# A change to a kernel

A Trainium2 kernel in Tile. Each change is traced through the code before it is run; then its result is given, and at the end why.

## The inputs

From the reference program:

~~~python
D_MODEL = 2048
BATCH = 1
SEQ = 512
DEPTH = 1
CTX_LEN = 256
GRID_W = 64
D_MIX = D_MODEL
GLA_HEADS = 4
GLA_DK = 128
GLA_DV = 256
GLA_KW = GLA_HEADS * GLA_DK
GLA_VW = GLA_HEADS * GLA_DV
GATE_RANK = 16
GATE_NORM = 16.0
CHUNK = 64
CONV_W = D_MIX - GLA_VW
CONV_K = 3
FFN_HIDDEN = -(-8 * D_MODEL // (3 * 256)) * 256
IN_COLS = 2 * GLA_KW + 2 * GLA_VW + 2 * GATE_RANK + 3 * CONV_W
EPS = 1e-6
kernel_name = "hymba_style_gla_shortconv_flow_block"
_drawn_inputs = setup_inputs
def setup_inputs(seed: int = 0) -> dict:
    key = jax.random.key(seed)
    ks = jax.random.split(key, 24)
    nrm = lambda k, shape, s: jax.random.normal(k, shape, jnp.float32) * s
    D, L = D_MODEL, DEPTH
    return {
        "x": nrm(ks[0], (BATCH, SEQ, D), 1.0),
        "c": nrm(ks[1], (BATCH, D), 1.0),
        "ctx": nrm(ks[2], (BATCH, CTX_LEN, D), 1.0),
        "c_ctx": nrm(ks[3], (D,), 1.0),
        "w_mod": nrm(ks[4], (L, D, 6 * D), 0.5 * D ** -0.5),
        "b_mod": nrm(ks[5], (L, 6 * D), 0.01),
        "norm1_g": 1.0 + nrm(ks[6], (L, D), 0.05),
        "norm2_g": 1.0 + nrm(ks[7], (L, D), 0.05),
        "w_in": nrm(ks[8], (L, D, IN_COLS), D ** -0.5),
        "w_gate_f": nrm(ks[9], (L, GATE_RANK, GLA_KW), GATE_RANK ** -0.5),
        "b_gate_f": nrm(ks[10], (L, GLA_KW), 0.1),
        "w_gate_b": nrm(ks[11], (L, GATE_RANK, GLA_KW), GATE_RANK ** -0.5),
        "b_gate_b": nrm(ks[12], (L, GLA_KW), 0.1),
        "gla_norm_g": 1.0 + nrm(ks[13], (L, GLA_DV), 0.05),
        "conv_w": nrm(ks[14], (L, CONV_K, CONV_W), CONV_K ** -0.5),
        "w_out": nrm(ks[15], (L, D_MIX, D), D_MIX ** -0.5),
        "w_ffn_gate": nrm(ks[16], (L, D, FFN_HIDDEN), D ** -0.5),
        "w_ffn_up": nrm(ks[17], (L, D, FFN_HIDDEN), D ** -0.5),
        "w_ffn_down": nrm(ks[18], (L, FFN_HIDDEN, D), FFN_HIDDEN ** -0.5),
        "final_g": 1.0 + nrm(ks[19], (D,), 0.05),
    }
def setup_inputs(seed=0):
    import zlib
    import numpy as np
    out = dict(_drawn_inputs(seed))
    spreads = {}
    factors = {'ctx': 3.25,
     'c_ctx': 4.959,
     'b_mod': 3.826,
     'norm2_g': 3.762,
     'w_gate_f': 3.641,
     'b_gate_f': 8.0,
     'w_gate_b': 3.18,
     'b_gate_b': 8.0,
     'gla_norm_g': 7.403}
    for name, (base, spread) in spreads.items():
        noise = np.random.default_rng([zlib.crc32(name.encode()), seed]).standard_normal(out[name].shape)
        drawn = base * np.exp(spread * noise) if base else spread * noise
        out[name] = __import__('jax').numpy.asarray(drawn.astype(out[name].dtype))
    for name, factor in factors.items():
        out[name] = (out[name] * factor).astype(out[name].dtype)
    return out
~~~

## The kernel

This version passes the check below. Parts that the changes do not touch are left out, as marked.

~~~python
from contextlib import ExitStack
import concourse.bass as bass
import concourse.tile as tile
from concourse import mybir
from concourse._compat import with_exitstack
F32 = mybir.dt.float32
F32R = mybir.dt.float32r
U8 = mybir.dt.uint8
AF = mybir.ActivationFunctionType
ALU = mybir.AluOpType
P = 128
D = 2048
KD = D // P
SEQ = 512
CTX = 256
NX = SEQ // P
NCT = CTX // P
HEADS = 4
DK = 128
DV = 256
CHUNK = 64
GRID_W = 64
CONV_T = 8
FFN = 5632
HT = FFN // P
HALF = SEQ // 2
NB = 512
# ... lines 28 to 33 stand in the diff
C_G1, C_G2, C_BMOD, C_GLA, C_CONV = 0, 16, 32, 128, 130
NCOLS = 154
B_ID, B_ONE = range(2)
B_TRIF, B_TRIB, B_SUFF, B_SUFB, B_MF, B_MB, B_ONE16, B_SELX, B_SELC = range(9)
NID, NBLK = 2, 9
S_SEL, S_QUAD = 0, 2
NSM = 34
@with_exitstack
def tile_hybrid_block(
    ctx: ExitStack,
    tc: tile.TileContext,
    xT, cT, xr, ccol, crow, fgrow, cid, cst, sm, cols, gates,
    wsc, wsh, wm2, wk, wv, wl, wq, wg, wc, wo, wu, wd,
    out,
):
    nc = tc.nc
# ... lines 50 to 57 stand in the diff
        return xpool.tile([P, SEQ], dtype, tag="t", name="big")
    def bank(name="bank"):
        return pspool.tile([P, 512], F32, tag="g", name=name, bufs=5)
    def abank(name="abank"):
        return pspool.tile([P, 512], F32, tag="a", name=name, bufs=3)
    def banks6():
        return [abank("acc6") for _ in range(3)] + [bank("acc6") for _ in range(3)]
    def mm(o, l, r, start, stop):
        nc.tensor.matmul(o, l, r, start=start, stop=stop, skip_group_check=True)
    def mm3(o, l, r, start, stop):
        mm(o, l[1], r[0], start, False)
        mm(o, l[0], r[1], False, False)
        mm(o, l[0], r[0], False, stop)
    def sl(pair, *idx):
        return pair[0][idx], pair[1][idx]
    def split(hi, lo, src, eng=None):
        nc.scalar.copy(hi, src)
        (eng or nc.vector).tensor_tensor(lo, src, hi, op=ALU.subtract)
    def split_scaled(hi, lo, src, scale):
        nc.scalar.activation(hi, src, AF.Copy, scale=scale)
        nc.vector.scalar_tensor_tensor(lo, src, scale, hi.bitcast(F32), op0=ALU.mult, op1=ALU.subtract)
    def split_shifted(hi, lo, src, shift):
        nc.scalar.activation(hi, src, AF.Identity, bias=shift)
        nc.vector.scalar_tensor_tensor(lo, src, shift, hi.bitcast(F32), op0=ALU.add, op1=ALU.subtract)
    def load_raw(src):
        n = src.shape[-1]
        r = wpool.tile([P, 1024], F32, tag="raw", name="raw", bufs=4)
        nc.sync.dma_start(r[:, :n], src)
        return r[:, :n]
    def load_w(src, k, eng=None):
        r = load_raw(src)
        n = r.shape[-1]
        hi = wpool.tile([P, 1024], F32R, tag="whi", name="whi", bufs=3)
        lo = wpool.tile([P, 1024], F32R, tag="wlo", name="wlo", bufs=3)
        split(hi[:, :n], lo[:, :n], r, eng)
        return (hi[:, :n].rearrange("p (k n) -> p k n", k=k),
                lo[:, :n].rearrange("p (k n) -> p k n", k=k))
# ... lines 95 to 98 left out
    def rsqrt_of_sum(pool, s, scale, n):
        ms = pool.tile([P, n], F32, tag="rs_m", name="rs_m", bufs=2)
        t = pool.tile([P, n], F32, tag="rs_t", name="rs_t", bufs=2)
        r = pool.tile([P, n], F32, tag="rs_r", name="rs_r", bufs=2)
        nc.vector.tensor_scalar(ms, s, scale, EPS, op0=ALU.mult, op1=ALU.add)
        nc.scalar.activation(t, ms, AF.Sqrt)
        nc.vector.reciprocal(r, t)
        nc.vector.tensor_tensor(t, r, r, op=ALU.mult)
        nc.vector.tensor_tensor(t, t, ms, op=ALU.mult)
        nc.vector.tensor_scalar(t, t, -0.5, 1.5, op0=ALU.mult, op1=ALU.add)
        nc.vector.tensor_tensor(r, r, t, op=ALU.mult)
        return r
    def row_bcast(ps, pool, r):
        for tt in range(r.shape[-1]):
# ... lines 113 to 126 left out
    ident, ones, one16 = cidt[:, B_ID, :], cidt[:, B_ONE, :], cstt[:, B_ONE16, :]
    onecol = cidt[:, B_ONE, 0:1]
    selt = smt[:, S_SEL : S_SEL + 2]
    es_hc = ExitStack()
    hcpool = es_hc.enter_context(tc.tile_pool(name="hcpool", bufs=1, side="right"))
    ccolt = hcpool.tile([P, KD, 2], F32, name="ccolt")
    silsh = hcpool.tile([P, 2, KD, 32], F32, tag="lg", name="silsh")
    sil, shs = silsh[:, 0], silsh[:, 1]
    bsc1 = hcpool.tile([P, KD], F32, name="bsc1")
# ... lines 136 to 138 left out
    nc.scalar.activation(sil[:, 0, 2:4], sil[:, 0, 2:4], AF.Silu)
    nc.scalar.activation(sil[:, :, 0:2], ccolt, AF.Silu)
    def mod_cols(src, c0, n):
        pm = bank("pm")
        w = n * P
        nk = SEQ // w
        for k0 in range(0, KD, nk):
            r = big().rearrange("p (k n) -> p k n", n=w)
            nc.sync.dma_start(r, src[k0 : k0 + nk, :, c0 * P : c0 * P + w].rearrange("k p n -> p k n"))
            for kk in range(nk):
# ... lines 149 to 151 left out
        if src is wsc and c0 == 0:
            nc.sync.dma_start(smt, sm)
            nc.sync.dma_start(colt, cols)
            nc.vector.tensor_scalar(bsc1, colt[:, C_BMOD + KD : C_BMOD + 2 * KD], 1.0, None, op0=ALU.add)
            wk0.append(load_w(wk[0], 2))
        tm = hcpool.tile([P, 512], F32, tag="tm", name="tm", bufs=1)
        nc.scalar.copy(tm[:, :w], pm[:, :w])
        pc = bank("pc")
# ... lines 160 to 163 left out
    saccx, saccc = big(), big()[:, :CTX]
    sc_at, sc_n = {0: 1, 1: 1, 2: 2, 4: 2, 6: 2, 8: 2, 10: 2, 12: 2, 14: 2}, {}
    def scaled_chunk(i):
        if i in sc_at:
            pcs = mod_cols(wsc, i, sc_at[i])
            for c in range(sc_at[i]):
                gx = hcpool.tile([P, 2], F32, tag="gx", name="gx", bufs=4)
                nc.vector.tensor_scalar(gx, pcs[:, 2 * c : 2 * c + 2], bsc1[:, i + c : i + c + 1], col(C_G1 + i + c),
                                        op0=ALU.add, op1=ALU.mult)
                sc_n[i + c] = gx
        gx = sc_n[i]
        xt = big()
        nc.sync.dma_start(xt, xT[:, i, :])
        ct = big()[:, :CTX]
# ... lines 178 to 184 stand in the diff
            split_scaled(hi, lo, src, gx[:, q : q + 1])
            dst.append((hi, lo))
            if i == 0:
                nc.scalar.activation(acc, src, AF.Square)
            else:
                sq = hcpool.tile([P, n], F32, tag=f"sq{q}", name="sq", bufs=2)
                nc.scalar.activation(sq, src, AF.Square)
                nc.gpsimd.tensor_tensor(acc, acc, sq, op=ALU.add)
    accs = banks6()
    acck, accc = accs[:HEADS], accs[HEADS:]
    scaled_chunk(0)
    for i in range(KD):
        if i % 2 == 0:
            wkp = load_w(wk[i // 2], 2) if i else wk0[0]
        if i + 1 < KD:
            scaled_chunk(i + 1)
        for h in range(HEADS):
            mm3(acck[h], sl(wkp, ALL, i % 2, slice(h * P, h * P + P)), hx[i], i == 0, i == KD - 1)
        for tt in range(NCT):
            mm3(accc[tt], sl(hc[i], ALL, slice(tt * P, tt * P + P)), sl(wkp, ALL, i % 2), i == 0, i == KD - 1)
# ... lines 205 to 208 left out
        for tt in range(NX):
            nc.gpsimd.tensor_copy(maskt[:, d, tt * P : tt * P + P], cstt[:, B_MF + d, :])
    kT, kc = [], []
    for h in range(HEADS):
        kT.append(big())
        (nc.scalar.copy if h % 2 else nc.vector.tensor_copy)(kT[h], acck[h])
    for tt in range(NCT):
        kc.append(big())
        (nc.scalar.copy if tt % 2 else nc.vector.tensor_copy)(kc[tt], accc[tt])
    pss = bank("pss")
    for tt in range(NX):
        mm(pss[:, tt : tt + 1], tok(saccx, tt), onecol, tt == 0, True)
    for tt in range(NCT):
        mm(pss[:, NX + tt : NX + tt + 1], tok(saccc, tt), onecol, False, True)
    r6 = rsqrt_of_sum(hcpool, pss[:, : NX + NCT], 1.0 / D, NX + NCT)
    rbx, rbc = big(), big()[:, :CTX]
    for dst, r in ((rbx, r6[:, :NX]), (rbc, r6[:, NX:])):
        pr = bank("pr")
        row_bcast(pr, hcpool, r)
        nc.scalar.copy(dst, pr[:, : dst.shape[-1]])
    wlt = big()
    wl3 = wlt.rearrange("p (k n) -> p k n", n=32)
    vx = [[None, None] for _ in range(HEADS)]
    vc = [[None, None] for _ in range(NCT)]
# ... lines 233 to 245 left out
    def stat(i, tt):
        if tt < NX:
            return sl(hx[i], ALL, slice(tt * P, tt * P + P))
        return sl(hc[i], ALL, slice((tt - NX) * P, (tt - NX) * P + P))
# ... lines 250 to 252 left out
    def lf_finish(pl, a, n):
        t = hcpool.tile([P, SEQ], F32, tag="lfs", name="lfs", bufs=1)
        nc.scalar.copy(t[:, :n], pl[:, :n])
        ps = bank("ps")
        mm(ps[:32, :n], smt[:, S_QUAD : S_QUAD + 32], t[:, :n], True, True)
        nc.scalar.copy(lfT[:32, a : a + n], ps[:32, :n])
# ... lines 259 to 261 left out
    pl = bank("pl")
    for i in range(KD):
        if i % 2 == 0:
            wvp = load_w(wv[0, i // 2], 2)
        for tt in range(NX + NCT):
            mm3(accv[tt], stat(i, tt), sl(wvp, ALL, i % 2), i == 0, i == KD - 1)
        if i % 4 == 3:
            pcs = mod_cols(wsh, i - 3, 4)
            for c in range(4):
                nc.vector.tensor_scalar(shs[:, i - 3 + c, 0:2], pcs[:, 2 * c : 2 * c + 2], col(C_BMOD + i - 3 + c),
                                        None, op0=ALU.add)
# ... lines 273 to 276 left out
    for tt in range(NX):
        for hh in range(2):
            if tt % 2 == 0:
                vx[hh][tt // 2] = xpool.tile([P, 2, DV], F32, tag="t", name="vx")
            nc.scalar.activation(vx[hh][tt // 2][:, tt % 2, :], accv[tt][:, hh * DV : hh * DV + DV], AF.Copy,
                                 scale=r6[:, tt : tt + 1])
    for tt in range(NCT):
        vc[tt][0] = big()
        nc.vector.tensor_scalar(vc[tt][0], accv[NX + tt], r6[:, NX + tt : NX + tt + 1], None, op0=ALU.mult)
    for h in range(HEADS):
        nc.vector.tensor_tensor(kT[h], kT[h], rbx, op=ALU.mult)
    nc.sync.dma_start(cbc, crow.partition_broadcast(P))
    nc.scalar.activation(cbc, cbc, AF.Silu)
    nmod, owed = [0], [0.0]
    def mod_some(n, last):
        owed[0] += n
        while owed[0] >= 1 and nmod[0] < last:
            j = nmod[0]
            for hf in range(2):
                w = load_raw(wm2[j][:, hf * 1024 : hf * 1024 + 1024])
                nc.vector.tensor_tensor_reduce(
                    out=w, in0=w, in1=cbc[:, hf * 1024 : hf * 1024 + 1024], scale=1.0, scalar=0.0,
# ... lines 299 to 305 stand in the diff
    def shares(i):
        if i == 0:
            sh_t["pl"] = bank("pl")
        pl, j = sh_t["pl"], 32 * (i % 4)
        for part in range(2):
            mm(pl[j : j + 32, :CTX], wl3[:, i, :], hc[i][part].bitcast(F32), i < 4 and part == 0, i >= 12 and part == 1)
        if i % 8 == 0:
            sh_t["pb"] = bank("pb")
        pb = sh_t["pb"]
        w = load_raw((wk if i < 8 else wv[0])[i % 8]).rearrange("p (k n) -> p k n", k=2)
# ... lines 316 to 319 left out
        if i % 8 == 7:
            t = hcpool.tile([P, SEQ], F32, tag="lfs", name="bs", bufs=1)
            nc.scalar.copy(t, pb)
            pbc = bank("pbc")
            mm(pbc, cstt[:, B_SELC, :], t, True, True)
            if i < 8:
                for tt in range(NCT):
                    nc.vector.scalar_tensor_tensor(kc[tt], kc[tt], r6[:, NX + tt : NX + tt + 1], pbc,
                                                   op0=ALU.mult, op1=ALU.add)
                pbk = bank("pbk")
# ... lines 330 to 333 left out
                for h in range(HEADS):
                    nc.vector.tensor_scalar(kT[h], kT[h], bk[:, 2 * h : 2 * h + 1], None, op0=ALU.add)
            else:
                for tt in range(NCT):
                    nc.vector.tensor_tensor(vc[tt][0], vc[tt][0], pbc, op=ALU.add)
                pbx = bank("pbx")
                mm(pbx, cstt[:, B_SELX, :], t, True, True)
                for hh in range(2):
                    for t2 in range(2):
                        for u in range(2):
                            v = vx[hh][t2][:, u, :]
                            nc.vector.tensor_tensor(v, v, pbx[:, hh * DV : hh * DV + DV], op=ALU.add)
    sh_t = {}
    accv = banks6()
    for i in range(KD):
        if i % 2 == 0:
            wvp = load_w(wv[1, i // 2], 2)
        for tt in range(NX + NCT):
            mm3(accv[tt], stat(i, tt), sl(wvp, ALL, i % 2), i == 0, i == KD - 1)
        if i < 4:
            shift_chunk(KD - 4 + i)
        if i < 5:
            lf_part(pl, KD - 5 + i)
        elif i == 5:
            lf_finish(pl, 0, SEQ)
# ... lines 359 to 364 stand in the diff
                vx[2 + hh][tt // 2] = xpool.tile([P, 2, DV], F32, tag="t", name="vx")
            nc.scalar.copy(vx[2 + hh][tt // 2][:, tt % 2, :], accv[tt][:, hh * DV : hh * DV + DV])
    for tt in range(NCT):
        vc[tt][1] = big()
        nc.vector.tensor_copy(vc[tt][1], accv[NX + tt])
    lf_finish(sh_t["pl"], SEQ, CTX)
    def log_gates(pool, tag, pzs, las):
        t = pool.tile([P, 2, 512], F32, tag=tag, name="lg")
        for i in range(2):
            nc.scalar.activation(t[:, i, :], pzs[i], AF.Abs)
        nc.scalar.activation(t, t, AF.Exp, scale=-1.0)
        nc.scalar.activation(t, t, AF.Ln, bias=onecol)
        for i in range(2):
            nc.vector.scalar_tensor_tensor(las[i], pzs[i], 0.0, t[:, i, :], op0=ALU.min, op1=ALU.subtract)
    def proj_units(acc, wsrc, x, units=(0, 1), part=ALL):
        for n, u in enumerate(units):
            w = load_w(wsrc[u], 8)
            for k in range(8):
                mm3(acc[:, part], sl(w, ALL, k), sl(x[8 * u + k], ALL, part), n == 0 and k == 0, n == 1 and k == 7)
            yield
    S0 = []
    q_t = {}
    def do_q(h):
        acc = abank("acc")
        yield from proj_units(acc, wq[h], hx)
        q_t[h] = big()
        nc.scalar.activation(q_t[h], acc, AF.Copy, scale=QSCALE)
    def do_ctx():
        las, kds = [], [[], []]
        for d in range(2):
            pzs = [bank("pzs") for _ in range(NCT)]
            for tt in range(NCT):
                mm(pzs[tt], lfT[:, SEQ + tt * P : SEQ + tt * P + P], gatet[:, d, :], True, True)
            las.append([big() for _ in range(NCT)])
            log_gates(hcpool, "lg", pzs, las[d])
            yield
        for d in range(2):
            for tt in range(NCT):
                pz = bank("pz")
# ... lines 404 to 407 left out
                tag, bufs = (("sq0", 2), (("lfs", "tm")[tt], 1))[d]
                e = hcpool.tile([P, 512], F32, tag=tag, name="kdc", bufs=bufs)
                nc.scalar.activation(e, pz, AF.Exp)
                nc.vector.tensor_tensor(e, e, kc[tt], op=ALU.mult)
                kds[d].append(e)
            yield
        S0[:] = [xpool.tile([P, 2, DV], F32, tag="t", name="s0") for h in range(HEADS)]
# ... lines 415 to 426 left out
    def do_g(h):
        for vh in range(2):
            acc = abank("acc")
# ... lines 430 to 434 left out
        for _ in stages:
            next(fill, None)
            mod_some(MOD_STEP, 64)
        for _ in fill:
# ... lines 439 to 442 left out
    gp = es_g.enter_context(tc.tile_pool(name="gp", bufs=1, side="right"))
# ... lines 444 to 450 left out
        for tt in range(NX):
# ... lines 452 to 456 left out
    def do_gla(h):
        pk = bank("pk")
        for tt in range(NX):
# ... lines 460 to 502 left out
        for step in range(NX):
# ... lines 504 to 518 left out
            for d in range(2):
                mm(opart(tts[d]), tok(qe[d], tts[d]), smid[d], step == 0, False)
            yield
        for tt in range(NX):
            mm(opart(tt), tok(sc, tt), vpart(tt), False, tt % 2 == 1)
        on = gp.tile([P, NX, DV], F32, tag="on", name="on")
        ss = gp.tile([P, NX], F32, tag="ss", name="ss")
        for tt in range(NX):
            nc.scalar.activation(on[:, tt, :], opart(tt), AF.Square, accum_out=ss[:, tt : tt + 1])
        r = rsqrt_of_sum(gp, ss, 1.0 / DV, NX)
        for tt in range(NX):
            nc.scalar.activation(on[:, tt, :], opart(tt), AF.Copy, scale=r[:, tt : tt + 1])
        yield
        for vh in range(2):
            pt = bank("pt")
            for tt in range(NX):
                nc.tensor.transpose(tok(pt, tt), on[:, tt, vh * P : vh * P + P], ident)
            m = mix[2 * h + vh]
            nc.vector.scalar_tensor_tensor(m, pt, col(C_GLA + vh), m, op0=ALU.mult, op1=ALU.mult)
    def do_conv(c):
        acc = abank("acc")
        yield from proj_units(acc, wc[2, c], hx)
        xs = big()
        nc.scalar.copy(xs, acc)
        acc = abank("acc")
        yield from proj_units(acc, wc[1, c], hx)
        nc.vector.tensor_tensor(xs, xs, acc, op=ALU.mult)
        y = big()
        w = [col(C_CONV + j * CONV_T + c) for j in range(3)]
        nc.vector.tensor_scalar(y, xs, w[1], None, op0=ALU.mult)
        y3 = y.rearrange("p (r t) -> p r t", t=GRID_W)
        u3 = xs.rearrange("p (r t) -> p r t", t=GRID_W)
        nc.vector.scalar_tensor_tensor(y3[:, :, 1:], u3[:, :, :-1], w[0], y3[:, :, 1:], op0=ALU.mult, op1=ALU.add)
        nc.vector.scalar_tensor_tensor(y3[:, :, :-1], u3[:, :, 1:], w[2], y3[:, :, :-1], op0=ALU.mult, op1=ALU.add)
        acc = abank("acc")
        yield from proj_units(acc, wc[0, c], hx)
        nc.vector.tensor_tensor(y, y, acc, op=ALU.mult)
        mix[8 + c] = y
    weave(do_gates(), (None for g in (do_g(0), do_conv(0)) for _ in g))
    for h in range(HEADS):
        fill = [do_conv(c) for c in (2 * h, 2 * h + 1) if c]
        if h + 1 < HEADS:
            fill.insert(0, do_g(h + 1))
        if h + 2 < HEADS:
            fill.insert(0, do_q(h + 2))
        weave(do_gla(h), (None for g in fill for _ in g))
    mod_some(64, 64)
    mod_finish(0, 64)
    nc.vector.tensor_scalar(gsc2, modv[:, 32:48], 1.0, None, op0=ALU.add)
# ... lines 568 to 669 stand in the diff
        def added(name, tt0, c):
            def f(acc):
                for t in range(2):
                    nc.vector.tensor_tensor(s[name][t], s[name][t], acc[t], op=ALU.add)
                    take(tt0 + t, c, s[name][t], None)
            return f
        def direct(acc):
            for t in range(2):
                take(2 + t, 0, None, acc[t])
# ... lines 679 to 744 stand in the diff
                if kk:
                    nc.vector.tensor_scalar(dst[:, kk, :], src, gsc2[:, k : k + 1], modv[:, 16 + k : 17 + k],
                                            op0=ALU.mult, op1=ALU.add)
                else:
# ... lines 749 to 793 stand in the diff
        A = new_a(nk)
        pieces = []
        for u in range(nk // 2):
            ld = []
            for hf in range(2):
                for kh in range(2):
                    t = xpool.tile([P, 2, HALF], F32, tag="t", name="ar")
                    k = h0 + kh * nk + 2 * u
# ... lines 802 to 824 stand in the diff
                o = y[tt][d]
                x = big()
                nc.sync.dma_start(x, xnd[tt, :, d * NB : d * NB + NB])
                nc.vector.tensor_tensor(o, o, gt2b[d], op=ALU.mult)
# ... lines 829 to 847 stand in the diff
    i = np.arange(P)
    a, b = i[:, None], i[None, :]
    w = np.float32(1.0 / GATE_NORM)
    h = P // 2
    cid = np.zeros((P, NID, P), np.float32)
    cid[:, B_ID] = a == b
    cid[:, B_ONE] = 1.0
    blk = np.zeros((P, NBLK, P), np.float32)
# ... lines 856 to 871 left out
def _layout(np, inputs):
# ... lines 873 to 878 left out
    def blocks(w, k1, k2, cols):
        c1, w2, c2 = cols
        cut = lambda m, k, c: m.reshape(-1, P, m.shape[1])[k][:, :, c * NB : c * NB + NB]
        return np.stack([cut(m, k, c).reshape(-1, 2, P, NB).transpose(0, 2, 1, 3).reshape(-1, P, 2 * NB)
                         for k in (k1, k2) for m, c in ((w, c1), (w2, c2))])
    def colmaj(v):
        return v.reshape(-1, P).T
    x, cx, c, cc = f("x")[0], f("ctx")[0], f("c")[0], f("c_ctx")
    w_in, w_mod = f("w_in")[0], f("w_mod")[0]
    cid, blk, sm = _constants(np)
    cols = np.concatenate(
        [colmaj(f("norm1_g")[0]), colmaj(f("norm2_g")[0]), colmaj(f("b_mod")[0]),
         colmaj(f("gla_norm_g")[0])] + [colmaj(f("conv_w")[0][j]) for j in range(3)], axis=1)
    gates = np.zeros((33, 2, 512), np.float32)
    gates[0:16, 0] = f("w_gate_f")[0]
    gates[16:32, 1] = f("w_gate_b")[0]
    gates[32, 0] = f("b_gate_f")[0]
# ... lines 896 to 902 stand in the diff
        r1, r2 = list(range(h0, h0 + n)), list(range(h0 + n, h0 + 2 * n))
        wd += [blocks(wfd, r1, r2, (2 * p, wfd, 2 * p + 1)).reshape(-1, P, 2 * NB) for p in range(NBD // 2)]
        h0 += 2 * n
    wd = np.concatenate(wd)
    return {
        "xT": x.T.reshape(KD, P, SEQ).transpose(1, 0, 2),
        "cT": cx.T.reshape(KD, P, CTX).transpose(1, 0, 2),
        "xr": x.reshape(NX, P, D),
        "ccol": np.stack([colmaj(c), colmaj(cc)], axis=2),
        "crow": c,
        "fgrow": f("final_g")[None],
        "cid": cid, "cst": blk, "sm": sm, "cols": cols, "gates": gates,
        "wsc": w_mod[:, 2048:4096].reshape(KD, P, D),
        "wsh": w_mod[:, 0:2048].reshape(KD, P, D),
        "wm2": w_mod[:, 4096:].T.reshape(64, P, D),
        "wk": kpairs(w_in[:, 512:1024]),
        "wv": np.stack([kpairs(w_in[:, 1024:1536]), kpairs(w_in[:, 1536:2048])]),
        "wl": w_in[:, 3072:3104].reshape(KD, P, 32).transpose(1, 0, 2),
# ... lines 921 to 923 left out
        "wo": np.stack([blocks(wo, k1, k2, (2 * p, wo, 2 * p + 1)) for p in range(NBD // 2)]),
        "wu": np.stack([blocks(wfg, halves[0], halves[1], (j, wfu, j)) for j in range(NPU)]),
        "wd": wd,
    }
def kernel(**inputs):
    import numpy as np
    import concourse.bacc as bacc
    from concourse.bass_utils import run_bass_kernel_spmd
    nc = bacc.Bacc("TRN2", target_bir_lowering=False, num_devices=1, dynamic_dma_scratch_size=1024)
    arrays, args = {}, []
    for name, a in _layout(np, inputs).items():
        arrays[name] = np.ascontiguousarray(a)
        args.append(nc.dram_tensor(name, a.shape, mybir.dt.from_np(a.dtype), kind="ExternalInput").ap())
    args.append(nc.dram_tensor("out", (NX, P, D), F32, kind="ExternalOutput").ap())
    with tile.TileContext(nc) as tc:
        tile_hybrid_block(tc, *args)
    r = run_bass_kernel_spmd(nc, [arrays], core_ids=[0])
    return np.ascontiguousarray(r.results[0]["out"]).reshape(1, SEQ, D)
~~~

## The check

Each version is built for the chip and then run in the instruction-level simulator with its race detector on. The run must end, and the outputs must be finite and agree with the reference within bounds. A version can fail by a data race, a semaphore race, a deadlock, NaN or inf, wrong values, a read of memory that it has not written, or a refusal by the build. The simulator fills memory that was never written with NaN and refuses most reads of bytes that still belong to an earlier tile. Tile gives a tile its slot at its first write; tiles of one tag take their slots in the order in which the code first writes them, while other ready work may be reordered; a deadlock over slots is found when the kernel is built.

## Change 1, to the kernel above

~~~diff
--- before.py
+++ after.py
@@ -28,6 +28,7 @@
 NBD = D // NB
 NPU = FFN // NB
 GROUPS = (6, 6, 6, 4)
+MIX1, MIX2 = (8, 9, 10, 11, 0, 1, 2, 3), (12, 13, 4, 5, 14, 15, 6, 7)
 EPS = 1e-6
 GATE_NORM = 16.0
 QSCALE = DK ** -0.5
@@ -50,8 +51,9 @@
     ALL = slice(None)
     cpool = ctx.enter_context(tc.tile_pool(name="cpool", bufs=1))
     wpool = ctx.enter_context(tc.tile_pool(name="wpool", bufs=1))
-    xpool = ctx.enter_context(tc.tile_pool(name="xpool", bufs=72))
-    pspool = ctx.enter_context(tc.tile_pool(name="pspool", bufs=1, space=bass.MemoryType.PSUM))
+    xpool = ctx.enter_context(tc.tile_pool(name="xpool", bufs=56))
+    es_ps = ExitStack()
+    pspool = es_ps.enter_context(tc.tile_pool(name="pspool", bufs=1, space=bass.MemoryType.PSUM))
     es_ep = ExitStack()
     epool = es_ep.enter_context(tc.tile_pool(name="epool", bufs=1, side="right"))
     def big(dtype=F32):
@@ -178,7 +180,11 @@
         nc.sync.dma_start(ct, cT[:, i, :])
         for n, src, acc, dst, q in ((SEQ, xt, saccx, hx, 0), (CTX, ct, saccc, hc, 1)):
             if q == 0:
-                hi, lo = (xpool.tile([P, n], F32R, tag="t", name=name) for name in ("hhi", "hlo"))
+                if i % 2:
+                    both = wpool.tile([P, 2, n], F32R, tag="ch", name="hhl", bufs=8)
+                    hi, lo = both[:, 0, :], both[:, 1, :]
+                else:
+                    hi, lo = (xpool.tile([P, n], F32R, tag="t", name=name) for name in ("hhi", "hlo"))
             else:
                 both = xpool.tile([P, 2, n], F32R, tag="t", name="chl")
                 hi, lo = both[:, 0, :], both[:, 1, :]
@@ -299,7 +305,7 @@
                     op0=ALU.mult, op1=ALU.add, accum_out=modacc[:, j, hf : hf + 1])
             nmod[0] += 1
             owed[0] -= 1
-    MOD_STEP = 0.95
+    MOD_STEP = 0.7
     def mod_finish(a, b):
         nc.vector.tensor_tensor(modv[:, a:b], modacc[:, a:b, 0], modacc[:, a:b, 1], op=ALU.add)
         nc.vector.tensor_tensor(modv[:, a:b], modv[:, a:b], colt[:, C_BMOD + 32 + a : C_BMOD + 32 + b], op=ALU.add)
@@ -359,6 +365,7 @@
         else:
             for k in ((2 * i - 12, 2 * i - 11) if i < 12 else (i,)):
                 shares(k)
+        mod_some(1, 16)
     for tt in range(NX):
         for hh in range(2):
             if tt % 2 == 0:
@@ -568,102 +575,111 @@
     nc.vector.tensor_tensor(gsc2, gsc2, colt[:, C_G2 : C_G2 + KD], op=ALU.mult)
     es_g.close()
     es_ep.close()
-    fpool = ctx.enter_context(tc.tile_pool(name="fpool", bufs=1, side="right"))
+    fpool = ctx.enter_context(tc.tile_pool(name="fpool", bufs=1, side="right", reuse_waits="tile"))
+    es_ps.close()
+    ps2 = ctx.enter_context(tc.tile_pool(name="ps2", bufs=8, space=bass.MemoryType.PSUM, reuse_waits="tile"))
     A11, S1, S2, S4, S3, A12, A22 = range(7)
-    def f2k(name):
-        return fpool.tile([P, NB], F32, tag="e", name=name, bufs=8)
+    def bank8(name="bank8"):
+        return ps2.tile([P, 512], F32, tag="b", name=name)
+    def row2k(name):
+        return fpool.tile([P, NB], F32, tag="e", name=name, bufs=17)
     def new_a(nk):
         return [[None] * (nk // 2) for _ in range(7)]
     def a_unit(A, i, u):
         if A[i][u] is None:
             A[i][u] = tuple(xpool.tile([P, 2, HALF], F32R, tag="t", name=f"a{i}{p}") for p in "hl")
         return A[i][u]
-    def prep_a(A, pieces):
+    def prep_a(A, pieces, order=(A11, S1, S2, S4, S3, A12, A22), eng=None):
         tmp = {}
-        def put(n, i, src):
-            hi, lo = a_unit(A, i, pieces[n][0])
-            split(hi[:, pieces[n][1], :], lo[:, pieces[n][1], :], src)
+        tt = (eng or nc.vector).tensor_tensor
+        def put(u, sel, i, src):
+            hi, lo = a_unit(A, i, u)
+            split(hi[:, sel, :], lo[:, sel, :], src)
+        for i in order:
+            for u, sel, a11, a12, a21, a22 in pieces:
+                if i == S1:
+                    if u not in tmp:
+                        tmp[u] = xpool.tile([P, 2, HALF], F32, tag="t", name="s")
+                    tt(tmp[u][:, sel, :], a21(), a22(), op=ALU.add)
+                elif i == S2:
+                    tt(tmp[u][:, sel, :], tmp[u][:, sel, :], a11(), op=ALU.subtract)
+                elif i == S4:
+                    tt(tmp[u][:, sel, :], a12(), tmp[u][:, sel, :], op=ALU.subtract)
+                if i == S3:
+                    t = xpool.tile([P, 2, HALF], F32, tag="t", name="s3")[:, sel, :]
+                    tt(t, a11(), a21(), op=ALU.subtract)
+                    put(u, sel, i, t)
+                elif i in (S1, S2, S4):
+                    put(u, sel, i, tmp[u][:, sel, :])
+                else:
+                    put(u, sel, i, {A11: a11, A12: a12, A22: a22}[i]())
+            yield
+    ALL_STEPS = ("1", "5", "63", "7", "24")
+    def seven(A, wsrc, nk, after, steps=ALL_STEPS, before={}):
+        nu = nk // 2
         tt = nc.vector.tensor_tensor
-        for n, (u, sel, a11, a12, a21, a22) in enumerate(pieces):
-            put(n, A11, a11())
-        yield
-        for n, (u, sel, a11, a12, a21, a22) in enumerate(pieces):
-            if u not in tmp:
-                tmp[u] = xpool.tile([P, 2, HALF], F32, tag="t", name="s")
-            tt(tmp[u][:, sel, :], a21(), a22(), op=ALU.add)
-            put(n, S1, tmp[u][:, sel, :])
-        yield
-        for n, (u, sel, a11, a12, a21, a22) in enumerate(pieces):
-            t = tmp[u][:, sel, :]
-            tt(t, t, a11(), op=ALU.subtract)
-            put(n, S2, t)
-        yield
-        for n, (u, sel, a11, a12, a21, a22) in enumerate(pieces):
-            t = tmp[u][:, sel, :]
-            tt(t, a12(), t, op=ALU.subtract)
-            put(n, S4, t)
-        yield
-        for n, (u, sel, a11, a12, a21, a22) in enumerate(pieces):
-            t = xpool.tile([P, 2, HALF], F32, tag="t", name="s3")[:, sel, :]
-            tt(t, a11(), a21(), op=ALU.subtract)
-            put(n, S3, t)
-        yield
-        for n, (u, sel, a11, a12, a21, a22) in enumerate(pieces):
-            put(n, A12, a12())
-        yield
-        for n, (u, sel, a11, a12, a21, a22) in enumerate(pieces):
-            put(n, A22, a22())
-        yield
-    def seven(A, wsrc, nk, after, between=lambda n: None):
-        nu = nk // 2
-        chain = [None] * nu
-        tt = nc.vector.tensor_tensor
-        def raw(b, u):
-            return load_raw(wsrc(b, u))
-        def b11(u):
-            r = fpool.tile([P, 2 * NB], F32, tag="ch", name="ch", bufs=4)
-            nc.sync.dma_start(r, wsrc(0, u))
-            chain[u] = r
+        X, Y, Z, a, b = [], [], [], [None] * nu, [None] * nu
+        def held(bl, u):
+            r = wpool.tile([P, 2 * NB], F32, tag="ch", name="ch", bufs=8)
+            nc.sync.dma_start(r, wsrc(bl, u))
             return r
-        def t1(u):
-            tt(chain[u], raw(1, u), chain[u], op=ALU.subtract)
-            return chain[u]
-        def t2(u):
-            tt(chain[u], raw(3, u), chain[u], op=ALU.subtract)
-            return chain[u]
-        def t3(u):
-            r, r2 = raw(3, u), raw(1, u)
-            tt(r, r, r2, op=ALU.subtract)
-            return r
-        def t4(u):
-            tt(chain[u], raw(2, u), chain[u], op=ALU.subtract)
-            return chain[u]
-        X, Y, Z = [], [], []
-        plan = (
-            ("u1", A11, b11, X, abank, True), ("v", S1, t1, Y, bank, True), ("u2", S2, t2, X, None, False),
-            ("c12", S4, lambda u: raw(3, u), Y, None, False), ("u3", S3, t3, X, None, False),
-            ("c11", A12, lambda u: raw(2, u), Z, bank, True), ("c21", A22, t4, X, None, False),
-        )
-        for n, (name, i, src, acc, alloc, first) in enumerate(plan):
-            if first:
-                acc += [alloc("acc"), alloc("acc")]
+        def product(i, u, r, acc, first):
+            hi = wpool.tile([P, 1024], F32R, tag="whi", name="whi", bufs=3)
+            lo = wpool.tile([P, 1024], F32R, tag="wlo", name="wlo", bufs=3)
+            split(hi, lo, r)
+            if first and u == 0:
+                acc += [bank8("acc"), bank8("acc")]
+            for t in range(2):
+                for k in range(2):
+                    mm3(acc[t], sl(A[i][u], ALL, k, slice(t * P, t * P + P)),
+                        (hi[:, k * NB : k * NB + NB], lo[:, k * NB : k * NB + NB]),
+                        first and u == 0 and k == 0, u == nu - 1 and k == 1)
+        for step in steps:
+            if step in before:
+                before[step]()
             for u in range(nu):
-                r = src(u)
-                hi = wpool.tile([P, 1024], F32R, tag="whi", name="whi", bufs=3)
-                lo = wpool.tile([P, 1024], F32R, tag="wlo", name="wlo", bufs=3)
-                split(hi, lo, r)
-                for t in range(2):
-                    for k in range(2):
-                        mm3(acc[t], sl(A[i][u], ALL, k, slice(t * P, t * P + P)),
-                            (hi[:, k * NB : k * NB + NB], lo[:, k * NB : k * NB + NB]),
-                            first and u == 0 and k == 0, u == nu - 1 and k == 1)
-            after[name](acc)
-            between(n)
+                end = u == nu - 1
+                if step == "1":
+                    a[u] = held(0, u)
+                    product(A11, u, a[u], X, True)
+                    if end:
+                        after["u1"](X)
+                elif step == "5":
+                    b[u] = held(1, u)
+                    tt(a[u], b[u], a[u], op=ALU.subtract)
+                    product(S1, u, a[u], Y, True)
+                    if end:
+                        after["v"](Y)
+                elif step == "63":
+                    d = load_raw(wsrc(3, u))
+                    tt(a[u], d, a[u], op=ALU.subtract)
+                    product(S2, u, a[u], X, False)
+                    if end:
+                        after["u2"](X)
+                    product(S4, u, d, Y, False)
+                    tt(b[u], d, b[u], op=ALU.subtract)
+                    if end:
+                        after["c12"](Y)
+                elif step == "7":
+                    product(S3, u, b[u], X, False)
+                    if end:
+                        after["u3"](X)
+                else:
+                    c = load_raw(wsrc(2, u))
+                    if "2" in step:
+                        product(A12, u, c, Z, True)
+                        if end:
+                            after["c11"](Z)
+                    if "4" in step:
+                        tt(a[u], c, a[u], op=ALU.subtract)
+                        product(A22, u, a[u], X, False)
+                        if end:
+                            after["c21"](X)
     def sums(take):
         s = {}
         def copied(name):
             def f(acc):
-                s[name] = [f2k(name) for _ in range(2)]
+                s[name] = [row2k(name) for _ in range(2)]
                 for t in range(2):
                     nc.scalar.copy(s[name][t], acc[t])
             return f
@@ -679,66 +695,48 @@
         return {"u1": copied("u1"), "v": copied("v"), "u2": copied("u2"), "c12": added("u2", 0, 1),
                 "u3": added("v", 2, 1), "c11": added("u1", 0, 0), "c21": direct}
     def cols_to_row(a, name):
-        pt = bank("ptr")
+        pt = bank8("ptr")
         nc.tensor.transpose(pt[:KD, :P], modv[:, a : a + KD], ident)
-        t = fpool.tile([KD, P], F32, name=name)
+        t = row2k(name)[:KD, :P]
         nc.scalar.copy(t, pt[:KD, :P])
         row = tc.dram_tile([1, D], F32, name=name + "d")
-        nc.sync.dma_start(row.rearrange("a (k p) -> (a k) p", p=P), t)
+        nc.scalar.dma_start(row.rearrange("a (k p) -> (a k) p", p=P), t)
         return row
-    def bcast(row, d):
-        t = big()
-        nc.sync.dma_start(t, row[0, d * NB : d * NB + NB].partition_broadcast(P))
-        return t
+    def bcast(row, d, tile):
+        nc.sync.dma_start(tile, row[0, d * NB : d * NB + NB].partition_broadcast(P))
+        return tile
     gt1d, gt2d = cols_to_row(0, "gt1"), cols_to_row(48, "gt2")
     A = new_a(16 // 2)
     mx = lambda i, hf: (lambda: mix[i][:, hf * HALF : hf * HALF + HALF])
-    for _ in prep_a(A, [(k // 2, k % 2, mx(8 + k, 0), mx(k, 0), mx(8 + k, 1), mx(k, 1)) for k in range(8)]):
+    for _ in prep_a(A, [(n // 2, n % 2, mx(k, 0), mx(l, 0), mx(k, 1), mx(l, 1)) for n, (k, l) in enumerate(zip(MIX1, MIX2))]):
         pass
     xn = [[None] * NBD for _ in range(NX)]
     ssq = fpool.tile([P, NX, NBD], F32, name="ssq")
-    for p in range(NBD // 2):
-        gb = [bcast(gt1d, 2 * p + c) for c in range(2)]
-        for tt in range(NX):
-            for c in range(2):
-                xn[tt][2 * p + c] = big()
-                nc.sync.dma_start(xn[tt][2 * p + c], xr[tt, :, (2 * p + c) * NB : (2 * p + c) * NB + NB])
-        def take(tt, c, t, acc):
-            d = 2 * p + c
-            if t is None:
-                t = f2k("g21")
-                nc.vector.tensor_tensor(t, acc, gb[c], op=ALU.mult)
-            else:
-                nc.vector.tensor_tensor(t, t, gb[c], op=ALU.mult)
-            nc.vector.tensor_tensor(xn[tt][d], xn[tt][d], t, op=ALU.add)
-            nc.scalar.activation(t, xn[tt][d], AF.Square, accum_out=ssq[:, tt, d : d + 1])
-        seven(A, lambda b, u: wo[p, b, u], 8, sums(take))
     xnd = tc.dram_tile([NX, P, D], F32, name="xnd")
-    def row_scale(tt0, n):
+    def row_scale(ss, tt0, n):
         s = fpool.tile([P, n], F32, tag="ss", name="ss", bufs=2)
-        nc.vector.tensor_reduce(s, ssq[:, tt0 : tt0 + n, :], axis=mybir.AxisListType.X, op=ALU.add)
+        nc.vector.tensor_reduce(s, ss[:, tt0 : tt0 + n, :], axis=mybir.AxisListType.X, op=ALU.add)
         return rsqrt_of_sum(fpool, s, 1.0 / D, n)
-    raws = {}
-    def norm2(hf):
-        r = row_scale(2 * hf, 2)
-        xs = [[None] * NBD for _ in range(2)]
-        for d in (0, 1, 2, 3):
+    raws, xs = {}, {}
+    def norm2_scale(hf):
+        r = row_scale(ssq, 2 * hf, 2)
+        for d in range(NBD):
             for t in range(2):
-                src = xn[2 * hf + t][d]
-                nc.sync.dma_start(xnd[2 * hf + t, :, d * NB : d * NB + NB], src)
-                xs[t][d] = big()
-                if t:
-                    nc.vector.tensor_scalar(xs[t][d], src, r[:, t : t + 1], None, op0=ALU.mult)
+                xs[2 * hf + t, d] = big()
+                if (d + t) % 2:
+                    nc.vector.tensor_scalar(xs[2 * hf + t, d], xn[2 * hf + t][d], r[:, t : t + 1], None, op0=ALU.mult)
                 else:
-                    nc.scalar.activation(xs[t][d], src, AF.Copy, scale=r[:, t : t + 1])
+                    nc.scalar.activation(xs[2 * hf + t, d], xn[2 * hf + t][d], AF.Copy, scale=r[:, t : t + 1])
+    def norm2_back(hf):
         for u in range(8):
-            pt = bank("pt")
-            dst = xpool.tile([P, 2, HALF], F32, tag="t", name="h2")
+            pt = bank8("pt")
+            dst = row2k("h2") if hf else xpool.tile([P, SEQ], F32, tag="t", name="h2")
+            dst = dst.rearrange("p (k t) -> p k t", k=2)
             for kk in range(2):
                 k = 2 * u + kk
                 for t in range(2):
                     nc.tensor.transpose(pt[:, (2 * kk + t) * P : (2 * kk + t) * P + P],
-                                        xs[t][k // 4][:, k % 4 * P : k % 4 * P + P], ident)
+                                        xs[2 * hf + t, k // 4][:, k % 4 * P : k % 4 * P + P], ident)
             for kk in range(2):
                 k = 2 * u + kk
                 src = pt[:, kk * HALF : kk * HALF + HALF]
@@ -749,45 +747,75 @@
                     nc.scalar.activation(dst[:, kk, :], src, AF.Identity, scale=gsc2[:, k : k + 1],
                                          bias=modv[:, 16 + k : 17 + k])
             raws[hf, u] = dst
-    A = new_a(8)
-    norm2(0)
+    A2 = new_a(8)
     rw = lambda hf, u: (lambda: raws[hf, u])
-    gen = prep_a(A, [(u, ALL, rw(0, u), rw(0, 4 + u), rw(1, u), rw(1, 4 + u)) for u in range(4)])
-    next(gen)
+    gen = prep_a(A2, [(u, ALL, rw(0, u), rw(0, 4 + u), rw(1, u), rw(1, 4 + u)) for u in range(4)],
+                 (A11, A12, S1, S2, S4, S3, A22))
+    def half_a():
+        norm2_scale(0)
+        norm2_back(0)
+        next(gen)
+        next(gen)
+    for p in range(NBD // 2):
+        gb = [None, None]
+        def load_x(p=p, gb=gb):
+            for c in range(2):
+                gb[c] = bcast(gt1d, 2 * p + c, row2k("gb"))
+                for tt in range(NX):
+                    xn[tt][2 * p + c] = row2k("xn") if p == 0 else big()
+                    nc.sync.dma_start(xn[tt][2 * p + c], xr[tt, :, (2 * p + c) * NB : (2 * p + c) * NB + NB])
+        def take(tt, c, t, acc):
+            d = 2 * p + c
+            if t is None:
+                t = row2k("g21")
+                nc.vector.tensor_tensor(t, acc, gb[c], op=ALU.mult)
+            else:
+                nc.vector.tensor_tensor(t, t, gb[c], op=ALU.mult)
+            nc.vector.tensor_tensor(xn[tt][d], xn[tt][d], t, op=ALU.add)
+            nc.scalar.activation(t, xn[tt][d], AF.Square, accum_out=ssq[:, tt, d : d + 1])
+            nc.scalar.dma_start(xnd[tt, :, d * NB : d * NB + NB], xn[tt][d])
+        before = {"63": load_x}
+        if p:
+            before["7"] = half_a
+        seven(A, lambda b, u: wo[p, b, u], 8, sums(take), ("1", "5", "63", "2", "7", "4") if p else ALL_STEPS, before)
+    norm2_scale(1)
+    A = A2
     actd = tc.dram_tile([HT, P, SEQ], F32, name="actd")
     acts = {}
+    def half_b():
+        norm2_back(1)
+        for _ in gen:
+            pass
     def back(j, q):
-        pt = bank("pt")
+        pt = bank8("pt")
         for tt in range(NX):
             nc.tensor.transpose(tok(pt, tt), acts[j][tt][:, q * P : q * P + P], ident)
-        t = big()
+        t = row2k("at")
         nc.scalar.copy(t, pt)
-        nc.sync.dma_start(actd[4 * j + q], t)
+        nc.scalar.dma_start(actd[4 * j + q], t)
     for j in range(NPU):
         got = acts[j] = [None] * NX
         ups = {}
         def take(tt, c, t, acc):
             if c == 1:
                 ups[tt] = t
-                return
-            if t is None:
-                t = f2k("g21")
-                nc.scalar.activation(t, acc, AF.Silu)
+            elif t is None:
+                got[tt] = row2k("g21")
+                nc.scalar.activation(got[tt], acc, AF.Silu)
             else:
+                got[tt] = t
                 nc.scalar.activation(t, t, AF.Silu)
-            nc.vector.tensor_tensor(t, t, ups[tt], op=ALU.mult)
-            got[tt] = t
-        def between(n):
-            if j == 0 and n == 0:
-                norm2(1)
-                for _ in gen:
-                    pass
-            if j and n < 4:
-                back(j - 1, n)
-        seven(A, lambda b, u: wu[j, b, u], 8, sums(take), between)
+            if tt in ups and got[tt] is not None:
+                nc.vector.tensor_tensor(got[tt], got[tt], ups[tt], op=ALU.mult)
+        if j == 0:
+            steps, before = ("1", "2", "5", "63", "7", "4"), {"5": half_b}
+        else:
+            steps = ALL_STEPS
+            before = {s: (lambda q=q: back(j - 1, q)) for q, s in enumerate(("5", "63", "7", "24"))}
+        seven(A, lambda b, u: wu[j, b, u], 8, sums(take), steps, before)
     for q in range(4):
         back(NPU - 1, q)
-    y = [[big() for _ in range(NBD)] for _ in range(NX)]
+    y = [[row2k("y") for _ in range(NBD)] for _ in range(NX)]
     ssf = fpool.tile([P, NX, NBD], F32, name="ssf")
     h0 = w0 = 0
     for g, nk in enumerate(GROUPS):
@@ -802,23 +830,28 @@
                     nc.sync.dma_start(t, actd[k : k + 2, :, hf * HALF : hf * HALF + HALF].rearrange("k p t -> p k t"))
                     ld.append(lambda t=t: t)
             pieces.append((u, ALL, *ld))
-        for _ in prep_a(A, pieces):
+        for _ in prep_a(A, pieces, eng=nc.gpsimd):
             pass
         last = g == len(GROUPS) - 1
         if last:
-            gt2b = [bcast(gt2d, d) for d in range(NBD)]
+            gt2b = [bcast(gt2d, d, big()) for d in range(NBD)]
         for p in range(NBD // 2):
+            fast = last and p == 1
             def upd(tt0, c, new):
                 def f(acc):
                     for t in range(2):
                         o = y[tt0 + t][2 * p + c]
                         if g == 0 and new:
                             nc.scalar.copy(o, acc[t])
+                        elif fast:
+                            nc.vector.tensor_tensor(o, o, acc[t], op=ALU.add)
                         else:
-                            nc.vector.tensor_tensor(o, o, acc[t], op=ALU.add)
+                            s = big()
+                            nc.scalar.copy(s, acc[t])
+                            nc.gpsimd.tensor_tensor(o, o, s, op=ALU.add)
                         if last and not new:
                             finish_block(tt0 + t, 2 * p + c)
-                    if last and p == 1 and c == 0 and not new:
+                    if fast and c == 0 and not new:
                         finish_rows(tt0)
                 return f
             def finish_block(tt, d):
@@ -829,19 +862,18 @@
                 nc.vector.tensor_tensor(o, o, x, op=ALU.add)
                 nc.scalar.activation(x, o, AF.Square, accum_out=ssf[:, tt, d : d + 1])
             def finish_rows(tt0):
-                s = fpool.tile([P, 2], F32, tag="ss", name="ss", bufs=2)
-                nc.vector.tensor_reduce(s, ssf[:, tt0 : tt0 + 2, :], axis=mybir.AxisListType.X, op=ALU.add)
-                r = rsqrt_of_sum(fpool, s, 1.0 / D, 2)
+                r = row_scale(ssf, tt0, 2)
                 for t in range(2):
                     for d in range(NBD):
                         o = y[tt0 + t][d]
                         nc.vector.scalar_tensor_tensor(o, o, r[:, t : t + 1], fgb[d], op0=ALU.mult, op1=ALU.mult)
                         nc.sync.dma_start(out[tt0 + t, :, d * NB : d * NB + NB], o)
-            if last and p == 1:
-                fgb = [bcast(fgrow, d) for d in range(NBD)]
+            if fast:
+                fgb = [bcast(fgrow, d, big()) for d in range(NBD)]
             seven(A, lambda b, u: wd[w0 + b * (nk // 2) + u], nk, {
                 "u1": upd(0, 0, True), "v": upd(2, 1, True), "u2": upd(0, 1, True), "c12": upd(0, 1, False),
-                "u3": upd(2, 1, False), "c11": upd(0, 0, False), "c21": upd(2, 0, g == 0)})
+                "u3": upd(2, 1, False), "c11": upd(0, 0, False), "c21": upd(2, 0, g == 0)},
+                ("1", "5", "63", "2", "7", "4") if fast else ALL_STEPS)
             w0 += 2 * nk
         h0 += 2 * nk
 def _constants(np):
@@ -896,7 +928,7 @@
     gates[32, 1] = f("b_gate_b")[0]
     conv = w_in[:, 3104:]
     wo, wfg, wfu, wfd = f("w_out")[0], f("w_ffn_gate")[0], f("w_ffn_up")[0], f("w_ffn_down")[0]
-    k1, k2 = list(range(8, 16)), list(range(8))
+    k1, k2 = list(MIX1), list(MIX2)
     halves = list(range(8)), list(range(8, 16))
     wd, h0 = [], 0
     for n in GROUPS:
~~~

### Trace

1. Hunks in order.
 - Constants: adds `MIX1`, `MIX2`.
 - Pools: `xpool` goes from 72 to 56 slots of 2 KiB; `pspool` moves into `es_ps`.
 - `scaled_chunk`: odd `hx` pairs go to wpool tag `ch`, 8 slots of 4 KiB.
 - `MOD_STEP` drops to 0.7, and `mod_some(1, 16)` joins the second V loop.
 - Tail: `ps2` has 8 banks, `fpool` tag `e` has 17 slots; `prep_a` and `seven` are reordered, with steps "1", "5", "63", "7", "24".
 - Output projection: `xn`, `gb`, norm2 and the feed-forward temporaries change tags; `half_a` and `half_b` interleave.
 - Down projection: `prep_a` uses `nc.gpsimd`, `upd` goes through a copy, `row_scale` takes an argument.
 - Layout: `k1, k2 = list(MIX1), list(MIX2)`.

2. Space. `xpool` falls by 32 KiB and `ch` takes 8 × 4 = 32 KiB, so the left side is level. In the tail the old `fpool` held 8 × 2 + 4 × 4 = 32 KiB plus two 512-byte rows; the new one holds 17 × 2 = 34 KiB and the rows move into `e`. Growth is about 1 KiB. The contents of `cpool` are partly left out, so the total cannot be formed.

3. `hx` in `ch`. The odd chunks i = 1, 3, ..., 15 make eight tiles in eight slots, so all eight live together until their last projection. `held` uses the same tag and shape size later; its first write waits for the release. The `hx` share of `xpool` goes from 32 to 16 slots, which matches 72 − 56. No trouble in the front half.

4. Does the new K order match the weights? `prep_a` pairs `zip(MIX1, MIX2)` with n // 2, n % 2, and `blocks` cuts rows with `k1 = MIX1`, `k2 = MIX2` in order. Index lists cover 0 to 15 once. The values agree.

5. `seven` algebra. "1": a = B11. "5": b = B12, a = B12 − B11. "63": d = B22, a = d − a, S4 uses d, b = d − B12. "7": S3 with b. "4": a = B21 − a. These equal the removed `t1` to `t4`. The `b[u]` subtraction follows nothing that still needs B12. `added` for "v" in "7" follows "63", so `u2` has its c12 sum from Y and `v` its sum from X; for "2" before "5", `c11` adds to `u1`, already copied. Correct.

6. PSUM. X, Y, Z take 2 banks each, 6 of 8 in `ps2`, with 2 spare for `ptr` or `pt`. Each accumulator has its own bank and its own start. Closed.

7. GpSimd operands. In `upd` the accumulator is first copied by `nc.scalar.copy(s, acc[t])` to a `big()`, so `nc.gpsimd.tensor_tensor(o, o, s)` sees SBUF only. In `prep_a` with `eng=nc.gpsimd`, inputs are SBUF loads and `split` keeps scalar and vector. The Trainium skill states that GpSimd cannot touch PSUM; nothing here does.

8. Slots of `xpool` at the output projection. How many slots does A take? `new_a(16 // 2)` gives 4 units in each of 7 operands, and `a_unit` makes an `h` and an `l` tile, so 7 × 4 × 2 = 56 tiles, the whole new pool. The same A serves both p = 0 and p = 1, since `A = A2` comes only after the loop; no A tile can be released before its p = 1 product.

9. The inputs share that pool. `y = big()` with `mix[8 + c] = y` puts eight of the mix tiles in `xpool`. The lines that create `mix[0..7]` are left out. They are read by `prep_a` after `es_g.close()` and `es_ep.close()`, and 16 KiB more in a lasting pool would bring 184 + 34 + 16 = 234 KiB beside `fpool`, above 224. So `xpool` is where they fit.

10. `prep_a` by hand, order A11, S1, S2, S4, S3, A12, A22.
 - Start: 16 mix tiles.
 - A11: 24. S1: 8 more and 4 `s` tiles, 36. S2: 44. S4: 52, then the four `s` tiles go, 48.
 - S3: piece 0 needs `s3` plus two A tiles, 51. It is the last reader of `mix[8]` (both a11 and a21), so that tile goes. After eight pieces: 40 A tiles and the eight MIX2 tiles, 48.
 - A12: 8 more, 56. It frees nothing, since `mx(l, 1)` is still read by A22.
 - A22, piece 0: needs two tiles; 48 A and 8 mix occupy all 56.
 The first MIX2 tile, `mix[12]`, is freed only by the A22 split itself.

11. Can a later instruction free a slot? Only p = 1 products release A tiles, the first being step "1" on A11. Could the scheduler pull it ahead of A22? At p = 0 step "24" each u asks for `whi` and `wlo` for A12, then for A22. The split for A22 needs only `a[u]`, so it takes a slot of three, and the slot stays until the matmul with A22. After u = 0, 1, 2 those products hold all three `whi` slots; the A12 product of u = 3 gets none. First writes in a tag keep code order, so p = 1 step "1" stands behind them. The free `b` slots of `ch` do not help. No way out of the cycle: the A22 tile waits for a slot, the slot for a p = 1 product, that product for `whi`, `whi` for a matmul with A22.

12. Did the 72-slot version meet this? There 48 + 8 + 2 = 58 fits, and full A with mix was at most 64. The shrink to 56 counted the `hx` tiles that left, but these are already dead at this point and the peak here is a different one. One escape: if `mix[4..7]` lay outside `xpool`, the start of A22 would be 52, the peak 56 exactly, and it would fit. Step 9 speaks against that.

13. Remaining places. For p = 1, `load_x` takes 8 `big()` after A11 and S1 are gone. The `e` tag at p = 0 holds 8 `xn`, 2 `gb`, and up to 6 sums, 16 of 17. `half_a` runs after five operands have been released. `xnd` is written on the scalar queue and read on sync as a tracked DRAM tile.

14. Weighing. The arithmetic, operands and banks hold. The `xpool` demand of 58 against 56 at the first A22 piece does not depend on the schedule, and its release lies behind the instructions that wait. The forecast is a slot deadlock found while the kernel is built; the doubt is the unseen creation of `mix[0..7]`.

Verdict before the run: it deadlocks (chance of passing: 22 in 100).

### Result

The version deadlocked.

~~~text
DeadlockException: Deadlock detected!
Tile a6h_6050 (needed by I-6052, InstTensorCopy from kernel.py::76) is waiting for a slot of tag 't' of pool 'xpool' (bufs=56); all of that tag's slots are held by a0h_5862, a0h_5868, a0h_5874, a0h_5880, a0l_5863, a0l_5869, a0l_5875, a0l_5881, a1h_5888, a1h_5897, a1h_5906, a1h_5915, a1l_5889, a1l_5898, a1l_5907, a1l_5916, a2h_5923, a2h_5931, a2h_5939, a2h_5947, a2l_5924, a2l_5932, a2l_5940, a2l_5948, a3h_5955, a3h_5963, a3h_5971, a3h_5979, a3l_5956, a3l_5964, a3l_5972, a3l_5980, a4h_5988, a4h_5998, a4h_6008, a4h_6018, a4l_5989, a4l_5999, a4l_6009, a4l_6019, a5h_6026, a5h_6032, a5h_6038, a5h_60 [cut]
Tile raw_6938 (needed by I-6939, InstDMACopy from kernel.py::87) is waiting for a slot of tag 'raw' (without tag= or offset=, a tile's tag is its name) of pool 'wpool' (bufs=4); all of that tag's slots are held by raw_6595, raw_6830, raw_6866, raw_6902.
Tile whi_6597 (needed by I-6599, InstTensorCopy from kernel.py::76) is waiting for a slot of tag 'whi' (without tag= or offset=, a tile's tag is its name) of pool 'wpool' (bufs=3); all of that tag's slots are held by whi_6509, whi_6544, whi_6579.
Tile ch_6787 (needed by I-6788, InstDMACopy from kernel.py::624) is waiting for a slot of tag 'ch' (without tag= or offset=, a tile's tag is its name) of pool 'wpool' (bufs=8); all of that tag's slots are held by ch_6132, ch_6650, ch_6670, ch_6688, ch_6706, ch_6728, ch_6749, ch_6768.
If the tiles on a line above must be live at the same time, raise bufs= for their tag or give some of them another tag.
  line 970, in kernel: with tile.TileContext(nc) as tc:
~~~

## Trying a fix

Steps 10 and 11 found it: `a6h_6050`, the first A22 tile, meets 56 full `xpool` slots; the message's cut list likely ends with eight MIX2 mix tiles. A repair needs two slots; moving the last unit's sources, `mix[6]` and `mix[7]`, lets earlier units' releases feed later ones.

~~~diff
--- before.py
+++ after.py
@@ -708,4 +708,8 @@
     gt1d, gt2d = cols_to_row(0, "gt1"), cols_to_row(48, "gt2")
     A = new_a(16 // 2)
+    for i in MIX2[-2:]:
+        moved = row2k("mixe")
+        nc.vector.tensor_copy(moved, mix[i])
+        mix[i] = moved
     mx = lambda i, hf: (lambda: mix[i][:, hf * HALF : hf * HALF + HALF])
     for _ in prep_a(A, [(n // 2, n % 2, mx(k, 0), mx(l, 0), mx(k, 1), mx(l, 1)) for n, (k, l) in enumerate(zip(MIX1, MIX2))]):
~~~

With two sources in tag `e`, A22 starts at 54 slots, reaches 56, and each finished unit frees two. The copies add no space and leave `e` before the output sums need 16 of its 17 slots. The feed-forward operands again fill 56 exactly, but their A22 sources already sit in `e`. The doubt is whether the cut holders are those mix tiles, and whether a later fault was hidden. Chance of passing: 77 in 100.

The patched version passed the check.

The patch cures the fault: two `xpool` slots are free before A22, and every operand and step of the change stays. The run, which was not on a chip, bears out the inference that the cut holders included `mix[6]` and `mix[7]`, whose creating lines are left out. "each finished unit frees two" fails for the last unit, which frees `e` slots. Given up are two vector copies and two `e` slots until A22's last splits.

## Why change 1 failed

The deciding rule is Tile's: a slot returns only after its tile's last access, and first writes of one tag keep code order. A tile that replaces its own source therefore needs a free slot before the source can go. The p = 1 products that would free one cannot take a `whi` slot ahead of the p = 0 products that wait for A22. With 72 slots the same preparation had 14 to spare at its demand of 58.

On a chip. The build stops while the instructions are being ordered, so no program exists and nothing reaches a chip.

The trace in hindsight. Steps 10 and 11 decided it, and both counts hold.



Step 9 inferred from the space left, the creating lines being left out, that all mix tiles sit in `xpool`. The deadlock rules out step 12's escape: with four of them elsewhere the first A22 unit would have fitted, 52 + 2 = 54. The patched version makes a smaller form of that escape true, with two sources in `e`: 54 + 2 = 56.

The two copies of the patch do not add to step 13's 16 for `e`: they are first written before the output sums, and their last readers, the A22 splits, wait for no `e` slot.

To carry over. When a change shrinks a Tile pool, recount live tiles at every phase sharing the tag, not only where tiles were moved out. At each first write, ask whether the slot it needs is freed only by that instruction or by work behind it.
